# A change to a kernel

A Trainium2 kernel in raw Bass for eight cores. Each change is traced through the code before it is run; then its result is given, and at the end why.

## The inputs

From the reference program:

~~~python
D_MODEL = 1024
BATCH = 1
SEQ = 1024
DEPTH = 1
D_MIX = D_MODEL
CONV_WIDTH = D_MIX // 2
CONV_K = 3
ATTN_HEADS = 8
HEAD_DIM = 64
ATTN_WIDTH = ATTN_HEADS * HEAD_DIM
IDX_HEADS = 8
IDX_DIM = 64
TOPK_MAX = 256
Q_BLOCK = 128
GROUP_DIM = 64
N_GROUPS = D_MIX // GROUP_DIM
NORM_EPS = 1e-6
NEG_INF = -1e30
IN_SPLIT_SIZES = (CONV_WIDTH, CONV_WIDTH, CONV_WIDTH, CONV_WIDTH,
                  ATTN_WIDTH, ATTN_WIDTH, ATTN_WIDTH, ATTN_WIDTH,
                  IDX_HEADS * IDX_DIM, IDX_DIM, IDX_HEADS)
IN_COLS = sum(IN_SPLIT_SIZES)
kernel_name = "hybrid_shortconv_dsa_alibi_adaln"
_drawn_inputs = setup_inputs
def setup_inputs(seed: int = 0) -> dict:
    key = jax.random.key(seed)
    ks = jax.random.split(key, 12)
    f32 = jnp.float32
    x = jax.random.normal(ks[0], (BATCH, SEQ, D_MODEL), f32)
    c = jax.random.normal(ks[1], (BATCH, D_MODEL), f32)
    w_ada = jax.random.normal(ks[2], (DEPTH, D_MODEL, 3 * D_MODEL), f32) * (0.5 * D_MODEL ** -0.5)
    b_ada = jax.random.normal(ks[3], (DEPTH, 3 * D_MODEL), f32) * 0.02
    w_in = jax.random.normal(ks[4], (DEPTH, D_MODEL, IN_COLS), f32) * (D_MODEL ** -0.5)
    conv_w = jax.random.normal(ks[5], (DEPTH, CONV_K, CONV_WIDTH), f32) * (CONV_K ** -0.5)
    conv_b = jax.random.normal(ks[6], (DEPTH, CONV_WIDTH), f32) * 0.02
    idx_k_gain = 1.0 + 0.02 * jax.random.normal(ks[7], (DEPTH, IDX_DIM), f32)
    idx_k_bias = 0.02 * jax.random.normal(ks[8], (DEPTH, IDX_DIM), f32)
    mix_norm_gain = 1.0 + 0.02 * jax.random.normal(ks[9], (DEPTH, D_MIX), f32)
    w_out = jax.random.normal(ks[10], (DEPTH, D_MIX, D_MODEL), f32) * (D_MIX ** -0.5)
    final_gain = 1.0 + 0.02 * jax.random.normal(ks[11], (D_MODEL,), f32)
    return {"x": x, "c": c, "w_ada": w_ada, "b_ada": b_ada, "w_in": w_in,
            "conv_w": conv_w, "conv_b": conv_b, "idx_k_gain": idx_k_gain,
            "idx_k_bias": idx_k_bias, "mix_norm_gain": mix_norm_gain,
            "w_out": w_out, "final_gain": final_gain}
def setup_inputs(seed=0):
    import zlib
    import numpy as np
    out = dict(_drawn_inputs(seed))
    spreads = {}
    factors = {'conv_b': 8.0,
     'idx_k_gain': 4.777,
     'idx_k_bias': 5.523,
     'mix_norm_gain': 8.0,
     'final_gain': 2.824}
    for name, (base, spread) in spreads.items():
        noise = np.random.default_rng([zlib.crc32(name.encode()), seed]).standard_normal(out[name].shape)
        drawn = base * np.exp(spread * noise) if base else spread * noise
        out[name] = __import__('jax').numpy.asarray(drawn.astype(out[name].dtype))
    for name, factor in factors.items():
        out[name] = (out[name] * factor).astype(out[name].dtype)
    return out
~~~

## The kernel

This version passes the check below. Parts that the changes do not touch are left out, as marked.

~~~python
from contextlib import ExitStack
import concourse.bass as bass
from concourse import mybir
CORES = 8
P = 128
S = 1024
DM = 1024
KT = DM // P
NT = S // P
HALF = 512
HD = 64
HEADS = 8
PAIRS = HEADS // 2
GROUPS = HALF // HD
CT = HALF // P
# ... lines 16 to 24 left out
CW = P + HALO
COL = {"cb": 0, "cc": 512, "cx": 1024, "cz": 1536, "q": 2048, "k": 2560, "v": 3072, "az": 3584, "qi": 4096}
COL_KI = 4608
KIW = HD + HEADS
V_C, V_SCALE, V_SHIFT, V_CW, V_CB, V_GAIN, V_KG, V_KB, V_OWN, V_END = 0, 8, 16, 24, 36, 40, 48, 49, 50, 52
# ... lines 30 to 34 left out
ACT = mybir.ActivationFunctionType
# ... lines 36 to 47 stand in the diff
    with ExitStack() as ctx:
# ... lines 49 to 52 left out
        def sem(name):
            return ctx.enter_context(nc.semaphore(name))
        def region(*spec):
# ... lines 56 to 63 stand in the diff
        k_raw, k_sq, z_k, ki_s, qi2, qi_raw, _, over_first = region(
            ("k_raw", [P, S], F32), ("k_sq", [P, NT, HD], F32), ("z_k", [P, NT, HD], F32), ("ki_s", [P, S], F32R),
            ("qi2", [P, PAIRS, 2, 2, P], F32R), ("qi_raw", [P, S], F32), ("before_over", [P, S], F32),
# ... lines 67 to 75 left out
        _, wki_cat, wki_raw, wi_cat, centre, centre_gain = region(
            ("before_wki", [P, 6 * S], F32), ("wki_cat", [P, KT, P], F32R), ("wki_raw", [P, KT, KIW], F32),
            ("wi_cat", [P, KT, 2 * HEADS], F32R), ("centre", [P, 2, HD], F32), ("centre_gain", [P, P], F32))
        _, k2_raw, k2_hi = region(("before_k2", [P, 4 * S], F32), ("k2_raw", [P, SLAB], F32), ("k2_hi", [P, SLAB], F32R))
        _, k2_lo = region(("before_k2_lo", [P, 4 * S], F32), ("k2_lo", [P, SLAB], F32R))
        k_s = sb("k_s", [P, HEADS, S], F32R)
        (ring_raw,) = region(("ring_raw", [P, SLOTS, SLAB], F32))
        ring_lo = sb("ring_lo", [P, SLOTS, SLAB], F32R)
        ring_hi = sb("ring_hi", [P, SLOTS, SLAB], F32R)
        (h_raw,) = region(("h_raw", [P, KT, 2, CW], F32))
        h_own = sb("h_own", [P, KT, 2, CW], F32R)
# ... lines 87 to 90 left out
        (silu_row,) = region(("silu_row", [P, S], F32))
        z_gate = sb("z_gate", [P, 2, HALF], F32)
        ident = sb("ident", [P, P], F32)
        ones = sb("ones", [P, 1], F32)
        vec = sb("vec", [P, V_END], F32)
# ... lines 96 to 99 left out
        silu_c = sb("silu_c", [P, 3, KT], F32)
        half_gain = sb("half_gain", [P, KT], F32)
# ... lines 102 to 127 left out
        y_sq, y_c, o_raw, tap_out = row(late_a, 0), row(late_a, 4), row(late_a, 5), late_a[:, 3, HALF:HALF + P]
        b_v2, b_v = row(late_a, 3), late_a[:, 5, HALF:S]
        conv_in = late_b[:, 0:2, 0:4 * CW].rearrange("p t (a c n) -> p t a c n", a=2, c=2)
        final_gain, x_own, gate_part, gate_all = (rows2(late_b, r) for r in (0, 2, 4, 6))
        result, scaled, fin_sq = rows2(late_a, 0), rows2(late_a, 2), rows2(late_a, 4)
        ps_l = ps("ps_l", [P, 2, S])
        ps_p = ps("ps_p", [P, 2, HALF])
        ps_m = ps("ps_m", [P, 2, HALF])
        vec_in = sem("vec_in")
        x_loaded = [sem(f"x_loaded{i}") for i in range(KT)]
        ki_in = sem("ki_in")
# ... lines 139 to 142 left out
        late_in = sem("late_in")
        stored = [sem("stored0"), sem("stored1")]
        const_step = sem("const_step")
# ... lines 146 to 150 left out
        silu_spread = sem("silu_spread")
# ... lines 152 to 157 left out
        mod_made = sem("mod_made")
# ... lines 159 to 163 left out
        w_low = sem("w_low")
        w_used = sem("w_used")
# ... lines 166 to 169 left out
        centre_scaled = sem("centre_scaled")
        centre_turned = sem("centre_turned")
        centre_done = sem("centre_done")
# ... lines 173 to 176 left out
        ki_z = sem("ki_z")
        ki_turned = sem("ki_turned")
# ... lines 179 to 183 left out
        k_low = sem("k_low")
        qi_copied = sem("qi_copied")
# ... lines 186 to 200 left out
        gate_added = sem("gate_added")
# ... lines 202 to 209 left out
        u_made = sem("u_made")
# ... lines 211 to 216 left out
        selected = sem("selected")
# ... lines 218 to 225 left out
        var_done = sem("var_done")
# ... lines 227 to 234 stand in the diff
        fin_base = sem("fin_base")
# ... lines 236 to 238 left out
        silu_saved = sem("silu_saved")
        own_scaled = sem("own_scaled")
# ... lines 241 to 247 stand in the diff
        own_low = sem("own_low")
# ... lines 249 to 260 left out
        def loaded(name):
            if name in APART:
                return apart_in[APART.index(name)], 16
            i = PLACE[name]
            return w_loaded[i % SLOTS], 16 * (i // SLOTS + 1)
        def part(ring, name, **shape):
            form = "p (k n) -> p k n" if shape else None
            if name == "k2":
# ... lines 269 to 278 stand in the diff
        def in_halves(t):
            return t.rearrange("p (h n) -> p h n", h=2)
# ... lines 281 to 290 left out
        def cols(half):
            return slice(half * HALF, (half + 1) * HALF)
        def bank_of_v(t):
            return ps_m[:, t, :] if t < 2 else ps_l[:, (t - 2) % 4 // 2, cols(t % 2)]
        def doubled(t):
            return t.rearrange("p (g c n) -> p g c n", c=2, n=HD)
# ... lines 297 to 300 left out
        def groups(t):
            return t.rearrange("p (g n) -> p g n", n=HD)
# ... lines 303 to 306 left out
        def _(sp):
            sp.dma_start(vec[:], vecs).then_inc(vec_in, 16)
            def load_x(kt):
                sp.dma_start(x_in[:, kt, :], xt[:, kt, :]).then_inc(x_loaded[kt], 16)
            def load(name):
                i = PLACE[name]
                if i >= SLOTS:
                    before = STREAM[i - SLOTS]
                    if before in SPLIT:
                        sp.wait_ge(w_used, USED[before] + 1)
                    else:
                        sp.wait_ge(gate_added, int(before[1:]) + 1)
                sp.dma_start(ring_raw[:, i % SLOTS, :], stream[i]).then_inc(w_loaded[i % SLOTS], 16)
            def load_ada(a, kt):
# ... lines 321 to 341 stand in the diff
                sp.dma_start(wv_raw[:, 2 * i:2 * i + 2, :], w_v[:, 2 * i:2 * i + 2, :]).then_inc(v_in[i], 16)
            for name in STREAM[PLACE["k3"] + 1:]:
# ... lines 344 to 360 stand in the diff
            for h in range(2):
                sp.wait_ge(stored[h], 16)
        @block.gpsimd
        def _(pool):
            G = nc.gpsimd
# ... lines 366 to 383 left out
            def slab_low(name):
                pool.wait_ge(w_high, SPLIT[name] + 1)
                G.tensor_tensor(part(ring_lo, name), part(ring_raw, name), part(ring_hi, name).bitcast(F32),
                                ALU.subtract).then_inc(w_low, 1)
# ... lines 388 to 401 left out
            link(G.tensor_scalar(score[:], score[:], own[:, 0:1], NEG, ALU.is_lt, ALU.mult))
            G.affine_select(out=score[:, OWN:S], in_=score[:, OWN:S], compare_op=ALU.is_ge, fill=NEG, base=0,
                            pattern=[[-1, P]], channel_multiplier=1).then_inc(const_done, 1)
# ... lines 405 to 410 stand in the diff
                two = slice(2 * i, 2 * i + 2)
                G.tensor_tensor(wv_lo[:, two, :], wv_raw[:, two, :], wv_hi[:, two, :].bitcast(F32),
                                ALU.subtract).then_inc(wv_low, 1)
# ... lines 414 to 417 left out
            pool.wait_ge(v_mm, NT // 2)
            G.memset(gate_part, 0.0).then_inc(gate_cleared, 1)
            G.iota(neg_dist, pattern=[[HALF, 2], [1, HALF]], base=-OWN, channel_multiplier=-1,
                   allow_small_or_imprecise_dtypes=True).then_inc(dist_made, 1)
# ... lines 422 to 428 stand in the diff
                G.tensor_tensor(gate_part, gate_part, part(ring_raw, f"g{k}", k=2, n=HALF), ALU.add).then_inc(gate_added, 1)
# ... lines 430 to 460 left out
            slab_low("cc3")
            slab_low("cx3")
            conv_taps(1)
# ... lines 464 to 471 stand in the diff
            act.wait_ge(vec_in, 16)
            A.activation(silu_c[:, 0, :], vec[:, V_C:V_C + KT], ACT.Tanh, scale=0.5).then_inc(silu_tanh, 1)
            def square(kt):
                act.wait_ge(x_loaded[kt], 16)
                if kt >= 4:
                    act.wait_ge(x_summed, kt - 3)
                A.activation(sq[:, sq_slot(kt), :], x_in[:, kt, :], ACT.Square).then_inc(x_sq, 1)
            def scaled_high(kt):
                act.wait_ge(mod_made, kt + 1)
                A.activation(h_hi[:, kt, :], x_in[:, kt, :], ACT.Copy, scale=mod[:, 0, kt:kt + 1]).then_inc(h_high, 1)
            def slab_high(name):
                act.wait_ge(*loaded(name))
# ... lines 484 to 506 stand in the diff
            A.activation(root[:, 0, :], ps_m[:, 0, 0:NT], ACT.Sqrt, scale=1.0 / DM, bias=eps[:, 0:1]).then_inc(r_root, 1)
            act.wait_ge(r_spread, 1)
            A.activation(in_halves(r_all[:]), ps_m[:], ACT.Copy).then_inc(r_copied, 1)
# ... lines 510 to 513 left out
            def own_shifted(kt):
                if kt == 0:
                    act.wait_ge(own_scaled, 1)
                act.wait_ge(mod_made, KT + kt + 1)
                A.activation(h_raw[:, kt, 0, :], h_raw[:, kt, 0, :], ACT.Identity, scale=mod[:, 0, kt:kt + 1],
                             bias=mod[:, 1, kt:kt + 1]).then_inc(own_made, 1)
            def turned_high(dst, src, turned, done):
                for half in range(2):
                    act.wait_ge(turned, half + 1)
                    A.activation(dst[:, 2 * half:2 * half + 2, :, 0, :], two_pairs(src, half), ACT.Copy).then_inc(done, 1)
            def values_weight_high(i):
                act.wait_ge(v_in[i], 16)
# ... lines 526 to 549 stand in the diff
            act.wait_ge(ki_var, 1)
            A.activation(root_k[:, 0, :], kvar[:], ACT.Sqrt, scale=1.0 / HD, bias=eps[:, 0:1]).then_inc(ki_root, 1)
# ... lines 552 to 565 stand in the diff
                act.wait_ge(scored, i + 1)
                A.activation(bank_of_score(i), bank_of_score(i), ACT.Relu).then_inc(relu_done, 1)
# ... lines 568 to 576 left out
            def value_high(t):
                act.wait_ge(v_mm, t + 1)
                if t == 0:
                    act.wait_ge(rel_added, HEADS)
                A.activation(v_s[:, t, :, 0:HD], groups(bank_of_v(t)), ACT.Copy, scale=root[:, 1, t:t + 1]).then_inc(v_high, 1)
# ... lines 582 to 584 left out
            def gate_slab(k):
                act.wait_ge(*loaded(f"g{k}"))
                A.activation(part(ring_raw, f"g{k}"), part(ring_raw, f"g{k}"), ACT.Copy,
                             scale=silu_c[:, 2, k:k + 1]).then_inc(gate_scaled, 1)
# ... lines 589 to 604 left out
            slab_high("q1")
            slab_high("q2")
            act.wait_ge(w_used, USED["cb3"] + 1)
# ... lines 608 to 617 stand in the diff
            act.wait_ge(bv_summed, 1)
            A.activation(b_v2[0:2, :], ps_p[0:2, 0, :], ACT.Copy).then_inc(bv_taken, 1)
            slab_high("cx1")
# ... lines 621 to 640 left out
            def turned_p_high(h):
                for half in range(2):
                    act.wait_ge(p_turned, 2 * h + half + 1)
# ... lines 644 to 654 stand in the diff
                    last = A.activation(rs[:, 0, 1, h:h + 1], var[:, 1, h:h + 1], ACT.Sqrt, scale=1.0 / HD,
                                        bias=tiny[:, h:h + 1])
                last.then_inc(rs_root, 1)
            def conv_started(t):
                act.wait_ge(u_made, t + 1)
                A.activation(conv_t[:, t * P:(t + 1) * P], u[:, t * CW + 2:t * CW + 2 + P], ACT.Identity,
                             scale=vec[:, V_CW + 2 * CT + t:V_CW + 2 * CT + t + 1],
                             bias=vec[:, V_CB + t:V_CB + t + 1]).then_inc(conv_first, 1)
            for h in range(HEADS):
# ... lines 664 to 666 left out
                if h == 0:
                    slab_high("cc3")
                    slab_high("cx3")
                if h < 2:
# ... lines 671 to 698 stand in the diff
            act.wait_ge(fin_base, 1)
            act.wait_ge(fin_squared, 2)
            A.activation(fin[:, 3:4], fin[:, 1:2], ACT.Sqrt, scale=1.0 / DM, bias=fin[:, 2:3]).then_inc(fin_root, 1)
        @block.vector
        def _(dve):
# ... lines 704 to 715 left out
            def modulate(a, kt, silu):
                dve.wait_ge(ada_in[kt], 16 * (a + 1))
                V.tensor_tensor_reduce(ada[:, kt, :], ada[:, kt, :], silu, 1.0,
                                       vec[:, (V_SCALE, V_SHIFT)[a] + kt:(V_SCALE, V_SHIFT)[a] + kt + 1],
                                       ALU.mult, ALU.add, mod[:, a, kt:kt + 1]).then_inc(mod_made, 1)
            def sum_square(kt):
                dve.wait_ge(x_sq, kt + 1)
                if kt > 1:
                    dve.wait_ge(x_summed, kt - 1)
                V.tensor_tensor(sq[:, 0, :], sq[:, 0, :], sq[:, sq_slot(kt), :], ALU.add).then_inc(x_summed, 1)
            def scaled_low(kt):
                dve.wait_ge(h_high, kt + 1)
# ... lines 728 to 748 stand in the diff
            def keys_low(c):
# ... lines 750 to 753 left out
            def turned_low(dst, src, high, done):
                for half in range(2):
                    dve.wait_ge(high, half + 1)
                    two = slice(2 * half, 2 * half + 2)
                    V.tensor_tensor(dst[:, two, :, 1, :], two_pairs(src, half), dst[:, two, :, 0, :].bitcast(F32),
# ... lines 759 to 788 stand in the diff
            dve.wait_ge(ki_root, 1)
            link(V.reciprocal(root_k[:, 1, :], root_k[:, 0, :]))
            V.tensor_tensor(z_k[:], ki_parts(1), root_k[:, 1, :].unsqueeze(2).to_broadcast([P, NT, HD]),
                            ALU.mult).then_inc(ki_z, 1)
# ... lines 793 to 822 left out
            def queries_scaled():
                dve.wait_ge(w_used, USED["q3"] + 1)
                for half in range(2):
                    four = slice(4 * half, 4 * half + 4)
                    V.tensor_tensor(doubled(q_raw[:, half, :]),
# ... lines 828 to 838 stand in the diff
                link(V.tensor_scalar(junk[:], score[:], cand[:, 0:1].bitcast(F32), 0.0, ALU.is_ge, ALU.add,
# ... lines 840 to 889 left out
            def sum_out(pr):
# ... lines 891 to 903 left out
                for h in (2 * pr, 2 * pr + 1):
                    at = slice(h * HD, (h + 1) * HD)
# ... lines 906 to 908 left out
            def normalise(pr):
                dve.wait_ge(rs_root, pr + 2)
                two = slice(2 * pr, 2 * pr + 2)
                link(V.reciprocal(rs[:, 1, 1, two], rs[:, 0, 1, two]))
                for h in (2 * pr, 2 * pr + 1):
# ... lines 914 to 939 stand in the diff
                    dve.wait_ge(gate_spread, 1)
                    V.tensor_scalar(gate_all, ps_p[:], 1.0, None, ALU.mult).then_inc(gate_copied, 1)
# ... lines 942 to 945 left out
                    conv_norm()
# ... lines 947 to 958 stand in the diff
                dve.wait_ge(out_mm, h + 1)
                link(V.tensor_tensor(result[:, h, :], ps_p[:, h, :], gate_all[:, h, :], ALU.mult))
                V.tensor_tensor(result[:, h, :], result[:, h, :], x_own[:, h, :], ALU.add).then_inc(out_added, 1)
# ... lines 962 to 972 left out
        def _(pe):
            T = nc.tensor
            pe.wait_ge(const_step, 2)
            pe.wait_ge(silu_done, 1)
            for t in range(KT):
# ... lines 978 to 989 stand in the diff
                pe.wait_ge(h_low, kt + 1)
                for half in range(2):
                    dst = ps_l[:, 0, cols(half)]
# ... lines 993 to 996 left out
            def first_keys(c, kt):
                if kt == 0:
                    pe.wait_ge(w_low, SPLIT[f"k{c}"] + 1)
                    if c == 1:
                        pe.wait_ge(centre_done, 1)
                for half in range(2):
# ... lines 1003 to 1027 stand in the diff
                    last.then_inc(x_mm, 1)
            def keys_half(c, half, first=0, last=KT):
                for kt in range(first, last):
                    ins = keys(c, kt, half)
                if half == 1 and last == KT:
                    ins.then_inc(w_used, 1)
            def project_slab(group, i, dst):
                name = f"{group}{i}"
                pe.wait_ge(w_low, SPLIT[name] + 1)
                hi, lo = (part(r, name, k=2, n=HALF) for r in (ring_hi, ring_lo))
                for j in range(2):
                    kt = 2 * i + j
                    T.matmul(dst, own_tok(kt, 1), hi[:, j, :], start=(kt == 0), stop=False)
                    T.matmul(dst, own_tok(kt, 1), lo[:, j, :], start=False, stop=False)
                    last = T.matmul(dst, own_tok(kt, 0), hi[:, j, :], start=False, stop=(kt == KT - 1))
                last.then_inc(w_used, 1)
# ... lines 1044 to 1046 left out
            def turn(dst, src, n=4):
                for t in range(n):
                    last = T.transpose(dst[:, t * P:(t + 1) * P], src[:, t * P:(t + 1) * P], ident[:])
                return last
            def turn_heads(bank, src, half, done):
# ... lines 1052 to 1082 stand in the diff
                dst = ps_p[:, 1, 0:2 * HEADS]
# ... lines 1084 to 1095 stand in the diff
                    pe.wait_ge(k_low, 6)
                elif t == 2:
                    pe.wait_ge(rel_added, HEADS)
# ... lines 1099 to 1103 left out
                for i in range(3 * KT):
                    kt, (h, w) = i // 3, ((h_hi, wv_hi), (h_hi, wv_lo), (h_lo, wv_hi))[i % 3]
                    ins = T.matmul(dst, h[:, kt, tok], w[:, kt, :], start=(i == 0), stop=(i == 3 * KT - 1))
# ... lines 1107 to 1186 left out
            def weigh(h):
# ... lines 1188 to 1194 left out
                for kt in range(NT):
                    if kt % 4 == 0:
                        pe.wait_ge(pt_low, 2 * h + kt // 4 + 1)
                    for half in range(2):
                        last = T.matmul(dst, pt[:, h % 2, half, kt * P:(kt + 1) * P], v_s[:, kt, h, :],
# ... lines 1200 to 1217 stand in the diff
                    logits(h + 2)
# ... lines 1219 to 1230 left out
                if h == 4:
                    pe.wait_ge(gate_copied, 1)
                    pe.wait_ge(conv_tap, 2 * CT)
                    turn(ps_p[:, 1, :], conv_t).then_inc(conv_turned, 1)
                if h == 7:
                    pe.wait_ge(y_made, 1)
                    turn(ps_p[:, 0, :], y_c).then_inc(y_turned, 1)
            weigh(HEADS - 1)
            pe.wait_ge(y_made, 1 + 4)
            turn(ps_l[:, 1, 0:HALF], y_a, 2).then_inc(y_turned, 1)
            project_out(0)
            project_out(1)
            pe.wait_ge(y_made, 1 + 6)
# ... lines 1244 to 1252 stand in the diff
                project_out(KT - 1, [half])
def kernel(x, c, w_ada, b_ada, w_in, conv_w, conv_b, idx_k_gain, idx_k_bias, mix_norm_gain, w_out, final_gain):
# ... lines 1255 to 1261 left out
    x2, w, wa, wo = np.asarray(x)[0], tiles(np.asarray(w_in)[0]), tiles(np.asarray(w_ada)[0]), np.asarray(w_out)[0]
# ... lines 1263 to 1281 left out
    both = np.stack([wa_t[DM:2 * DM].reshape(KT, P, DM), wa_t[0:DM].reshape(KT, P, DM)])
# ... lines 1283 to 1293 left out
    for core in range(CORES):
# ... lines 1295 to 1299 left out
    ins = {n: nc.dram_tensor(n, a.shape, F32, kind="ExternalInput").ap() for n, a in maps[0].items()}
# ... lines 1301 to 1305 left out
~~~

## The check

Each version is built for the chip and then run in the instruction-level simulator with its race detector on. The run must end, and the outputs must be finite and agree with the reference within bounds. A version can fail by a data race, a semaphore race, a deadlock, NaN or inf, wrong values, a read of memory that it has not written, or a refusal by the build. The simulator fills memory that was never written with NaN and refuses most reads of bytes that still belong to an earlier tile.

## Change 1, to the kernel above

~~~diff
--- before.py
+++ after.py
@@ -36,12 +36,11 @@
 SLAB = 1024
 SLOTS = 5
 STREAM = (["k0", "k1"] + [f"qi{i}" for i in range(4)] + ["k3"]
-          + [f"{n}{i}" for n in ("az", "cz", "cb", "q", "g") for i in range(4)]
-          + [n for t in range(CT) for n in (f"cc{t}", f"cx{t}")]
-          + [f"g{i}" for i in range(4, KT)] + [f"wo{i}" for i in (0, 1, 2, 3, 4, 7)])
-APART = ["wo5", "wo6"]
+          + [f"{n}{i}" for n in ("az", "cz", "cb", "q") for i in range(4)] + [f"g{i}" for i in range(KT)]
+          + [n for t in range(CT) for n in (f"cc{t}", f"cx{t}")] + [f"wo{i}" for i in range(3)])
+APART = [f"wo{i}" for i in range(3, KT)]
 PLACE = {n: i for i, n in enumerate(STREAM + APART)}
-SPLIT = {n: i for i, n in enumerate([n for n in STREAM if n[0] not in "gw"] + [f"wo{i}" for i in range(KT)])}
+SPLIT = {n: i for i, n in enumerate(n for n in STREAM if n[0] not in "gw")}
 USED = {n: i for i, n in enumerate(["k0", "k1"] + [f"qi{i}" for i in range(4)] + ["k2"] + list(SPLIT)[6:])}
 TAKEN = {1: 0, 0: 1, 2: 2, 3: 3}
 def build(nc, xt, xo, vecs, w_ki, w_ada, w_v, w_k2, stream, gate_bias, fgain_in, out):
@@ -56,8 +55,7 @@
             with ExitStack() as st:
                 return [sb(name, shape, dt, st) for name, shape, dt in spec]
         late_b, late_a = region(("late_b", [P, KT, S], F32), ("late_a", [P, KT, S], F32))
-        _, yt_hi, yt_lo = region(("before_yt", [P, (2 * KT - 2) * S], F32), ("yt_hi", [P, KT, P], F32R),
-                                 ("yt_lo", [P, KT, P], F32R))
+        _, yt = region(("before_yt", [P, (2 * KT - 2) * S], F32), ("yt", [P, KT, P], F32))
         h_both = sb("h_both", [P, 2, KT, S], F32R)
         h_lo, h_hi = h_both[:, 0], h_both[:, 1]
         (x_in,) = region(("x_in", [P, KT, S], F32))
@@ -227,8 +225,7 @@
         rs_root = sem("rs_root")
         y_made = sem("y_made")
         y_turned = sem("y_turned")
-        y_high = sem("y_high")
-        y_low = sem("y_low")
+        y_ready = sem("y_ready")
         out_mm = sem("out_mm")
         out_added = sem("out_added")
         fin_squared = sem("fin_squared")
@@ -241,7 +238,7 @@
         k2_high = sem("k2_high")
         silu_moved = sem("silu_moved")
         k2_low = sem("k2_low")
-        apart_in = [sem("apart_in0"), sem("apart_in1")]
+        apart_in = [sem(f"apart_in{i}") for i in range(len(APART))]
         u_clear = sem("u_clear")
         own_made = sem("own_made")
         own_high = sem("own_high")
@@ -269,10 +266,9 @@
                 slab = (k2_raw if ring is ring_raw else k2_hi if ring is ring_hi else k2_lo)[:]
             elif name in APART:
                 at = APART.index(name)
-                if ring is ring_hi:
-                    return (h_lo[:, 4:6, HALF:S], h_hi[:, 0:2, HALF:S])[at]
-                r = (2, 6)[at]
-                return (late_b if ring is ring_raw else h_lo)[:, r:r + 2, HALF:S]
+                if at == 4:
+                    return late_a[:, KT - 1, :].rearrange("p (k n) -> p k n", k=2)
+                return (late_b[:, 2:4, HALF:S], late_b[:, 4:6, HALF:S], late_b[:, 6:8, HALF:S], late_a[:, 0:2, HALF:S])[at]
             else:
                 slab = ring[:, PLACE[name] % SLOTS, :]
             return slab.rearrange(form, **shape) if form else slab
@@ -321,21 +317,37 @@
                 if a == 1:
                     sp.wait_ge(mod_made, kt + 1)
                 sp.dma_start(ada[:, kt, :], w_ada[a, kt]).then_inc(ada_in[kt], 16)
+            sp.dma_start(wki_raw[:].rearrange("p k n -> p (k n)"), w_ki).then_inc(ki_in, 16)
+            load_ada(0, 0)
             load_x(0)
-            load_ada(0, 0)
-            sp.dma_start(wki_raw[:].rearrange("p k n -> p (k n)"), w_ki).then_inc(ki_in, 16)
             load("k0")
+            load_ada(0, 1)
             load_x(1)
-            load_ada(0, 1)
             load("k1")
-            for kt in range(2, KT):
-                load_x(kt)
-                load_ada(0, kt)
+            load_ada(0, 2)
+            load_x(2)
+            load_ada(0, 3)
+            load_x(3)
+            load_ada(0, 4)
+            load_ada(0, 5)
+            load_x(4)
+            load_ada(0, 6)
+            load_x(5)
+            load_ada(0, 7)
+            load_x(6)
+            load_x(7)
             sp.dma_start(k2_raw[:], w_k2).then_inc(k2_in, 16)
-            for kt in range(KT):
+            for kt in range(3):
                 load_ada(1, kt)
-            for i in range(4):
-                load(f"qi{i}")
+            load("qi0")
+            load_ada(1, 3)
+            load("qi1")
+            load_ada(1, 4)
+            load_ada(1, 5)
+            load("qi2")
+            load_ada(1, 6)
+            load_ada(1, 7)
+            load("qi3")
             load("k3")
             for i in range(4):
                 sp.wait_ge(mod_made, KT + i + 1)
@@ -344,17 +356,17 @@
                 if name == "g0":
                     sp.wait_ge(gate_cleared, 1)
                     sp.dma_start(gate_part[0:1], gate_bias.rearrange("(a h n) -> a h n", a=1, h=2)).then_inc(bias_in, 16)
-                if name == "cx2":
+                if name == "wo0":
                     sp.wait_ge(v_mm, NT)
+                    sp.wait_ge(selected, 1)
                     for at, apart in enumerate(APART):
                         sp.dma_start(part(ring_raw, apart), stream[PLACE[apart]].rearrange("p (k n) -> p k n", k=2)
                                      ).then_inc(apart_in[at], 16)
-                if name == "wo7":
-                    sp.wait_ge(u_made, CT)
-                    sp.dma_start(x_own, xo.rearrange("p (h n) -> p h n", h=2)).then_inc(late_in, 16)
-                    sp.dma_start(final_gain, fgain_in.rearrange("(a h n) -> a h n", a=1, h=2).to_broadcast([P, 2, HALF])
-                                 ).then_inc(late_in, 16)
                 load(name)
+            sp.wait_ge(u_made, CT)
+            sp.dma_start(x_own, xo.rearrange("p (h n) -> p h n", h=2)).then_inc(late_in, 16)
+            sp.dma_start(final_gain, fgain_in.rearrange("(a h n) -> a h n", a=1, h=2).to_broadcast([P, 2, HALF])
+                         ).then_inc(late_in, 16)
             for h in range(2):
                 sp.wait_ge(out_done, h + 1)
                 sp.dma_start(out[:, h * HALF:(h + 1) * HALF], scaled[:, h, :]).then_inc(stored[h], 16)
@@ -405,6 +417,8 @@
             pool.wait_ge(mod_made, KT + 4)
             for i in range(4):
                 slab_low(f"qi{i}")
+            pool.wait_ge(k2_high, 1)
+            G.tensor_tensor(k2_lo[:], k2_raw[:], k2_hi[:].bitcast(F32), ALU.subtract).then_inc(k2_low, 1)
             slab_low("k3")
             for i in range(4):
                 pool.wait_ge(wv_high, i + 1)
@@ -422,7 +436,7 @@
             for i in range(4):
                 slab_low(f"q{i}")
             pool.wait_ge(bias_in, 16)
-            for k in range(KT // 2):
+            for k in range(KT):
                 pool.wait_ge(gate_scaled, k + 1)
                 if k > 0:
                     pool.wait_ge(gate_added, k)
@@ -464,8 +478,6 @@
             for t in range(2, CT):
                 conv_product(t)
                 conv_taps(t)
-            for i in range(KT):
-                slab_low(f"wo{i}")
         @block.scalar
         def _(act):
             A = nc.scalar
@@ -484,23 +496,25 @@
                 A.activation(part(ring_hi, name), part(ring_raw, name), ACT.Copy).then_inc(w_high, 1)
             act.wait_ge(const_step, 1)
             A.activation(tiny[:, 0:1], eps[:], ACT.Sqrt)
-            square(0)
-            act.wait_ge(silu_spread, 1)
-            A.activation(in_halves(silu_row[:]), ps_m[:], ACT.Copy).then_inc(silu_saved, 1)
-            scaled_high(0)
             act.wait_ge(ki_in, 16)
             A.activation(wki_cat[:, :, 0:HD], wki_raw[:, :, 0:HD], ACT.Copy).then_inc(ki_w_high, 1)
             A.activation(wi_cat[:, :, 0:HEADS], wki_raw[:, :, HD:KIW], ACT.Copy).then_inc(ki_w_high, 1)
+            act.wait_ge(silu_spread, 1)
+            A.activation(in_halves(silu_row[:]), ps_m[:], ACT.Copy).then_inc(silu_saved, 1)
+            act.wait_ge(x_loaded[0], 16)
+            scaled_high(0)
             slab_high("k0")
+            square(0)
             square(1)
             scaled_high(1)
             slab_high("k1")
-            for kt in range(2, KT):
+            for kt in range(2, KT - 2):
                 square(kt)
-                if kt < 6:
-                    scaled_high(kt)
-            scaled_high(6)
-            scaled_high(7)
+                scaled_high(kt)
+            square(KT - 2)
+            square(KT - 1)
+            scaled_high(KT - 2)
+            scaled_high(KT - 1)
             act.wait_ge(k2_in, 16)
             A.activation(k2_hi[:], k2_raw[:], ACT.Copy).then_inc(k2_high, 1)
             act.wait_ge(x_mm, 1)
@@ -526,24 +540,27 @@
                 act.wait_ge(mod_made, KT + 4 + i + 1)
                 two = slice(2 * i, 2 * i + 2)
                 A.activation(wv_hi[:, two, :], wv_raw[:, two, :], ACT.Copy).then_inc(wv_high, 1)
-            for kt in range(3):
+            def own_halves_high(a):
+                act.wait_ge(own_made, 4 * a + 4)
+                four = slice(4 * a, 4 * a + 4)
+                A.activation(h_own[:, four, 1, :], h_raw[:, four, 0, :], ACT.Copy).then_inc(own_high, 1)
+            for kt in range(4):
                 own_shifted(kt)
             act.wait_ge(k_raw_made, 1)
             A.activation(ps_l[:, 0, :], silu_row[:], ACT.Copy).then_inc(silu_moved, 1)
-            own_shifted(3)
             slab_high("qi0")
+            own_halves_high(0)
             keys_high(1)
             slab_high("qi1")
             own_shifted(4)
             own_shifted(5)
+            slab_high("qi2")
             own_shifted(6)
             own_shifted(7)
-            act.wait_ge(own_made, KT)
-            A.activation(h_own[:, :, 1, :], h_raw[:, :, 0, :], ACT.Copy).then_inc(own_high, 1)
+            own_halves_high(1)
             A.activation(shift2[:, :, 0], mod[:, 1, :], ACT.Copy).then_inc(shift_high, 1)
             act.wait_ge(ki_bias, 1)
             A.activation(k_raw[0:HD, :], k_raw[0:HD, :], ACT.Identity, bias=b_ki[0:HD, 0:1]).then_inc(ki_copied, 1)
-            slab_high("qi2")
             act.wait_ge(ki_tok, 1)
             A.activation(k_sq[:], ki_parts(0), ACT.Square).then_inc(ki_sq, 1)
             slab_high("qi3")
@@ -552,14 +569,14 @@
             keys_high(0)
             slab_high("k3")
             values_weight_high(0)
+            act.wait_ge(w_used, USED["qi3"] + 1)
+            A.activation(doubled(qi_raw[:]), groups(ps_p[:, 0, :]).unsqueeze(2).to_broadcast([P, HEADS, 2, HD]),
+                         ACT.Copy).then_inc(qi_copied, 1)
             values_weight_high(1)
             act.wait_ge(ki_turned, 1)
             for half in range(2):
                 A.activation(ki_s[0:HD, cols(half)], ps_l[0:HD, 0, cols(half)], ACT.Identity,
                              bias=vec[0:HD, V_KB:V_KB + 1]).then_inc(ki_high, 1)
-            act.wait_ge(w_used, USED["qi3"] + 1)
-            A.activation(doubled(qi_raw[:]), groups(ps_p[:, 0, :]).unsqueeze(2).to_broadcast([P, HEADS, 2, HD]),
-                         ACT.Copy).then_inc(qi_copied, 1)
             values_weight_high(2)
             turned_high(qi2, ps_p, qi_turned, qi_high)
             for i in range(HEADS):
@@ -608,10 +625,12 @@
             A.activation(c_b[:], ps_p[:, 0, :], ACT.Copy).then_inc(cb_copied, 1)
             slab_high("q3")
             value_high(4)
-            for k in range(KT // 2):
+            for k in range(KT - 3):
+                gate_slab(k)
+            value_high(5)
+            for k in range(KT - 3, KT):
                 gate_slab(k)
             slab_high("cc0")
-            value_high(5)
             slab_high("cx0")
             slab_high("cc1")
             value_high(6)
@@ -644,11 +663,11 @@
                     if h >= 2:
                         act.wait_ge(pv_done, h - 1)
                     A.activation(pt[:, h % 2, 0, cols(half)], ps_l[:, 1, cols(half)], ACT.Copy).then_inc(pt_high, 1)
-            def mixed_high(n, first, last, bank):
+            def mixed(n, first, last, bank):
                 act.wait_ge(y_turned, n + 1)
                 for kt in range(first, last):
-                    A.activation(yt_hi[:, kt, :], bank[:, (kt - first) * P:(kt - first + 1) * P], ACT.Copy,
-                                 scale=half_gain[:, kt:kt + 1]).then_inc(y_high, 1)
+                    A.activation(yt[:, kt, :], bank[:, (kt - first) * P:(kt - first + 1) * P], ACT.Copy,
+                                 scale=half_gain[:, kt:kt + 1]).then_inc(y_ready, 1)
             def attention_root(pr):
                 act.wait_ge(var_done, 2 * (pr + 1) + (1 if pr >= 2 else 0))
                 for h in (2 * pr, 2 * pr + 1):
@@ -671,28 +690,17 @@
                     conv_copy(h + 2)
                 if h < CT:
                     conv_started(h)
-                if h == 3:
-                    slab_high("wo0")
-                    slab_high("wo1")
-                if h == 4:
-                    slab_high("wo2")
-                    slab_high("wo3")
-                if h == 5:
-                    slab_high("wo4")
-                    slab_high("wo5")
                 if h == 6:
                     act.wait_ge(var_done, 1 + 4)
                     A.activation(rs[:, 0, 0, :], var[:, 0, :], ACT.Sqrt, scale=1.0 / HD, bias=eps[:, 0:1]).then_inc(rs_root, 1)
                     attention_root(0)
                     attention_root(1)
-                    slab_high("wo6")
             attention_root(2)
-            mixed_high(0, 0, CT, ps_p[:, 0, :])
-            mixed_high(1, CT, CT + 2, ps_l[:, 1, 0:HALF])
-            slab_high("wo7")
+            mixed(0, 0, CT, ps_p[:, 0, :])
+            mixed(1, CT, CT + 2, ps_l[:, 1, 0:HALF])
             attention_root(3)
-            mixed_high(2, CT + 2, CT + 3, ps_l[:, 1, HALF:])
-            mixed_high(3, CT + 3, KT, ps_m[:, 0, :])
+            mixed(2, CT + 2, CT + 3, ps_l[:, 1, HALF:])
+            mixed(3, CT + 3, KT, ps_m[:, 0, :])
             for h in range(2):
                 act.wait_ge(out_added, h + 1)
                 A.activation(fin_sq[:, h, :], result[:, h, :], ACT.Square, accum_out=fin[:, h:h + 1]).then_inc(fin_squared, 1)
@@ -728,21 +736,29 @@
                 V.scalar_tensor_tensor(h_lo[:, kt, :], x_in[:, kt, :], mod[:, 0, kt:kt + 1], h_hi[:, kt, :].bitcast(F32),
                                        ALU.mult, ALU.subtract).then_inc(h_low, 1)
             silu_bank = ps_m[:].rearrange("p a n -> p (a n)")
+            dve.wait_ge(const_step, 7)
+            V.tensor_scalar(centre_gain[:], centre_gain[:], vec[:, V_KG:V_KG + 1], None, ALU.mult).then_inc(centre_scaled, 1)
             dve.wait_ge(silu_saved, 1)
             modulate(0, 0, silu_bank)
             scaled_low(0)
-            dve.wait_ge(const_step, 7)
-            V.tensor_scalar(centre_gain[:], centre_gain[:], vec[:, V_KG:V_KG + 1], None, ALU.mult).then_inc(centre_scaled, 1)
-            for kt in range(1, KT):
-                modulate(0, kt, silu_bank if kt < 6 else silu_row[:])
-                if kt < KT - 1:
-                    sum_square(kt)
+            dve.wait_ge(centre_turned, 1)
+            V.tensor_scalar(centre[:, 1, :], ps_p[:, 1, 0:HD], 1.0, None, ALU.mult).then_inc(centre_done, 1)
+            for kt in range(1, 4):
+                modulate(0, kt, silu_bank)
                 scaled_low(kt)
-                if kt == 3:
-                    dve.wait_ge(centre_turned, 1)
-                    V.tensor_scalar(centre[:, 1, :], ps_p[:, 1, 0:HD], 1.0, None, ALU.mult).then_inc(centre_done, 1)
-                if kt == KT - 2:
-                    sum_square(KT - 1)
+                sum_square(kt)
+            modulate(0, 4, silu_bank)
+            modulate(0, 5, silu_bank)
+            scaled_low(4)
+            sum_square(4)
+            modulate(0, 6, silu_bank)
+            scaled_low(5)
+            sum_square(5)
+            modulate(0, 7, silu_bank)
+            sum_square(6)
+            scaled_low(6)
+            sum_square(7)
+            scaled_low(7)
             def keys_scaled(c):
                 dve.wait_ge(w_used, USED[f"k{c}"] + 1)
                 V.tensor_tensor(bank_of_k(c), bank_of_k(c), in_halves(r_all[:]), ALU.mult).then_inc(k_scaled, 1)
@@ -759,30 +775,34 @@
                                     ALU.subtract).then_inc(done, 1)
             def shift(kt, silu=silu_row[:]):
                 modulate(1, kt, silu)
+            def own_halves_low(a):
+                dve.wait_ge(own_high, a + 1)
+                four = slice(4 * a, 4 * a + 4)
+                V.tensor_tensor(h_own[:, four, 0, :], h_raw[:, four, 0, :], h_own[:, four, 1, :].bitcast(F32),
+                                ALU.subtract).then_inc(own_low, 1)
             shift(0)
-            shift(1)
             dve.wait_ge(r_root, 1)
             V.reciprocal(root[:, 1, :], root[:, 0, :]).then_inc(r_inverse, 1)
-            dve.wait_ge(k2_high, 1)
-            V.tensor_tensor(k2_lo[:], k2_raw[:], k2_hi[:].bitcast(F32), ALU.subtract).then_inc(k2_low, 1)
+            shift(1)
             shift(2)
+            shift(3)
             dve.wait_ge(r_copied, 1)
             V.tensor_tensor(h_raw[:, :, 0, :], x_in[:, :, OWN - HALO:S],
                             r_all[:, OWN - HALO:S].unsqueeze(1).to_broadcast([P, KT, CW]), ALU.mult).then_inc(own_scaled, 1)
             dve.wait_ge(ki_mm, 1)
             dve.wait_ge(own_scaled, 1)
             V.tensor_tensor(k_raw[:], ps_l[:, 0, :], r_all[:], ALU.mult).then_inc(k_raw_made, 1)
-            shift(3)
             keys_scaled(1)
             dve.wait_ge(silu_moved, 1)
-            for kt in range(4, KT):
-                shift(kt, ps_l[:, 0, :])
+            shift(4, ps_l[:, 0, :])
+            shift(5, ps_l[:, 0, :])
             keys_low(1)
+            own_halves_low(0)
+            shift(6, ps_l[:, 0, :])
+            shift(7, ps_l[:, 0, :])
             dve.wait_ge(ki_bias_mm, 1)
             V.tensor_scalar(b_ki[0:HD, :], ps_l[0:HD, 0, 0:1], 1.0, None, ALU.mult).then_inc(ki_bias, 1)
-            dve.wait_ge(own_high, 1)
-            V.tensor_tensor(h_own[:, :, 0, :], h_raw[:, :, 0, :], h_own[:, :, 1, :].bitcast(F32),
-                            ALU.subtract).then_inc(own_low, 1)
+            own_halves_low(1)
             keys_scaled(0)
             dve.wait_ge(ki_sq, 1)
             V.tensor_reduce(kvar[:], k_sq[:], axis=mybir.AxisListType.X, op=ALU.add).then_inc(ki_var, 1)
@@ -828,11 +848,6 @@
                                     groups(ps_p[:, 1, :])[:, four, :].unsqueeze(2).to_broadcast([P, 4, 2, HD]),
                                     head_scale[:, four].unsqueeze(2).unsqueeze(3).to_broadcast([P, 4, 2, HD]),
                                     ALU.mult).then_inc(q_scaled, 1)
-            def gate_sum(k):
-                dve.wait_ge(*loaded(f"g{k}"))
-                dve.wait_ge(gate_added, k)
-                V.scalar_tensor_tensor(gate_part, part(ring_raw, f"g{k}", k=2, n=HALF), silu_c[:, 2, k:k + 1], gate_part,
-                                       ALU.mult, ALU.add).then_inc(gate_added, 1)
             link(V.memset(cand[:], 0))
             def bisect(i):
                 junk = over_first if i <= 2 else over
@@ -914,26 +929,14 @@
                     at = slice(h * HD, (h + 1) * HD)
                     V.scalar_tensor_tensor(y_a[:, at], o_raw[:, at], rs[:, 1, 1, h:h + 1], z_gate[:, 0, at], ALU.mult,
                                            ALU.mult).then_inc(y_made, 1)
-            def mixed_low(first, last, bank):
-                dve.wait_ge(y_high, last)
-                for kt in range(first, last):
-                    V.scalar_tensor_tensor(yt_lo[:, kt, :], bank[:, (kt - first) * P:(kt - first + 1) * P],
-                                           half_gain[:, kt:kt + 1], yt_hi[:, kt, :].bitcast(F32), ALU.mult,
-                                           ALU.subtract).then_inc(y_low, 1)
             value_low(7)
             turned_low(q2, ps_m, q_high, q_low)
             mask(0)
             mask(1)
-            gate_sum(4)
             for h in range(HEADS):
                 turned_p_low(h)
                 if h + 2 < HEADS:
                     mask(h + 2)
-                if h == 0:
-                    gate_sum(5)
-                if h == 1:
-                    gate_sum(6)
-                    gate_sum(7)
                 if h in (2, 4):
                     sum_out(h // 2 - 1)
                 if h == 3:
@@ -947,12 +950,8 @@
             normalise(0)
             normalise(1)
             normalise(2)
-            mixed_low(0, CT, ps_p[:, 0, :])
             sum_out(3)
-            mixed_low(CT, CT + 2, ps_l[:, 1, 0:HALF])
-            mixed_low(CT + 2, CT + 3, ps_l[:, 1, HALF:])
             normalise(3)
-            mixed_low(CT + 3, KT, ps_m[:, 0, :])
             dve.wait_ge(late_in, 32)
             dve.wait_ge(gate_copied, 1)
             for h in range(2):
@@ -978,12 +977,15 @@
                 last = T.matmul(ps_m[:, t // 4, t % 4 * P:(t % 4 + 1) * P], silu_c[:, 2, t:t + 1].to_broadcast([P, P]),
                                 ident[:], start=True, stop=True)
             last.then_inc(silu_spread, 1)
-            def keys(c, kt, half):
+            def keys(c, kt, half, parts=(0, 1)):
                 hi, lo = (part(r, f"k{c}", k=KT, n=P)[:, kt, :] for r in (ring_hi, ring_lo))
                 dst = bank_of_k(c)[:, half, :]
-                T.matmul(dst, hi, h_hi[:, kt, cols(half)], start=(kt == 0), stop=False)
-                T.matmul(dst, hi, h_lo[:, kt, cols(half)], start=False, stop=False)
-                return T.matmul(dst, lo, h_hi[:, kt, cols(half)], start=False, stop=(kt == KT - 1))
+                if 0 in parts:
+                    T.matmul(dst, hi, h_hi[:, kt, cols(half)], start=(kt == 0), stop=False)
+                    ins = T.matmul(dst, hi, h_lo[:, kt, cols(half)], start=False, stop=False)
+                if 1 in parts:
+                    ins = T.matmul(dst, lo, h_hi[:, kt, cols(half)], start=False, stop=(kt == KT - 1))
+                return ins
             def index_key(kt):
                 if kt == 0:
                     pe.wait_ge(ki_w_low, 1)
@@ -1003,25 +1005,21 @@
                     last = keys(c, kt, half)
                 if kt == KT - 1:
                     last.then_inc(w_used, 1)
+            pe.wait_ge(centre_scaled, 1)
+            T.transpose(ps_p[:, 1, 0:HD], centre_gain[0:HD, :], ident[0:HD, 0:HD]).then_inc(centre_turned, 1)
             for kt in range(KT):
                 index_key(kt)
                 first_keys(0, kt)
-                if kt == 0:
-                    pe.wait_ge(centre_scaled, 1)
-                    T.transpose(ps_p[:, 1, 0:HD], centre_gain[0:HD, :], ident[0:HD, 0:HD]).then_inc(centre_turned, 1)
                 if kt == KT - 1:
                     pe.wait_ge(r_inverse, 1)
                     for t in range(NT):
                         last = T.matmul(ps_m[:, t // 4, t % 4 * P:(t % 4 + 1) * P],
                                         root[:, 1, t:t + 1].to_broadcast([P, P]), ident[:], start=True, stop=True)
                     last.then_inc(r_spread, 1)
-                if kt == 1:
-                    first_keys(1, 0)
-                if kt >= 1:
-                    first_keys(1, kt)
-                if kt == 6:
+                first_keys(1, kt)
+                if kt == KT - 2:
                     pe.wait_ge(x_summed, KT - 1)
-                    pe.wait_ge(mod_made, 6)
+                    pe.wait_ge(mod_made, KT)
                     pe.wait_ge(silu_saved, 1)
                     for t in range(NT):
                         last = T.matmul(ps_m[:, 0, t:t + 1], sq[:, 0, t * P:(t + 1) * P], ones[:, 0:1], start=True, stop=True)
@@ -1052,31 +1050,32 @@
                 for h in range(4):
                     last = T.transpose(bank[:, half, h * P:(h + 1) * P], src[:, half, h * P:(h + 1) * P], ident[:])
                 last.then_inc(done, 1)
+            def keys_parts(c, half, which, first=0, last=KT):
+                for kt in range(first, last):
+                    ins = keys(c, kt, half, (which,))
+                return ins
             pe.wait_ge(r_copied, 1)
-            pe.wait_ge(k2_low, 1)
-            keys_half(2, 0)
-            keys_half(2, 1, 0, 2)
+            pe.wait_ge(k2_high, 1)
+            keys_parts(2, 0, 0)
+            keys_parts(2, 1, 0, 0, 4)
+            pe.wait_ge(own_low, 1)
+            pe.wait_ge(k_low, 2)
+            project_slab("qi", 0, ps_p[:, 0, :])
+            project_slab("qi", 1, ps_p[:, 0, :])
             pe.wait_ge(mod_made, 2 * KT)
             pe.wait_ge(k_raw_made, 1)
             for kt in range(KT):
                 last = T.matmul(ps_l[0:HD, 0, 0:1], wki_raw[:, kt, 0:HD], mod[:, 1, kt:kt + 1], start=(kt == 0),
                                 stop=(kt == KT - 1))
             last.then_inc(ki_bias_mm, 1)
-            keys_half(2, 1, 2, 4)
+            keys_parts(2, 1, 0, 4, 6)
+            pe.wait_ge(own_low, 2)
+            project_slab("qi", 2, ps_p[:, 0, :])
             pe.wait_ge(ki_copied, 1)
             for t in range(NT):
                 last = T.matmul(ps_l[:, 0, t * P:(t + 1) * P], k_raw[:, t * P:(t + 1) * P],
                                 centre[:].rearrange("p a n -> p (a n)"), start=True, stop=True)
             last.then_inc(ki_tok, 1)
-            pe.wait_ge(own_low, 1)
-            pe.wait_ge(k_low, 2)
-            project_slab("qi", 0, ps_p[:, 0, :])
-            project_slab("qi", 1, ps_p[:, 0, :])
-            project_slab("qi", 2, ps_p[:, 0, :])
-            pe.wait_ge(ki_z, 1)
-            for t in range(NT):
-                last = T.transpose(ps_l[0:HD, 0, t * P:(t + 1) * P], z_k[:, t, :], ident[:])
-            last.then_inc(ki_turned, 1)
             project_slab("qi", 3, ps_p[:, 0, :])
             pe.wait_ge(ki_w_low, 2)
             for kt in range(KT):
@@ -1084,12 +1083,19 @@
                 T.matmul(dst, own_tok(kt, 1), wi_cat[:, kt, :], start=(kt == 0), stop=False)
                 last = T.matmul(dst[:, 0:HEADS], own_tok(kt, 0), wi_cat[:, kt, 0:HEADS], start=False, stop=(kt == KT - 1))
             last.then_inc(wi_mm, 1)
-            keys_half(2, 1, 4, 5)
+            keys_parts(2, 1, 0, 6, 8)
+            pe.wait_ge(k2_low, 1)
+            keys_parts(2, 0, 1, 0, 4)
             pe.wait_ge(qi_copied, 1)
             turn_heads(ps_p, in_halves(qi_raw[:]), 0, qi_turned)
             pe.wait_ge(wi_taken, 1)
             turn_heads(ps_p, in_halves(qi_raw[:]), 1, qi_turned)
-            keys_half(2, 1, 5, KT)
+            pe.wait_ge(ki_z, 1)
+            for t in range(NT):
+                last = T.transpose(ps_l[0:HD, 0, t * P:(t + 1) * P], z_k[:, t, :], ident[:])
+            last.then_inc(ki_turned, 1)
+            keys_parts(2, 0, 1, 4, KT)
+            keys_parts(2, 1, 1).then_inc(w_used, 1)
             def value_passes(t):
                 if t == 0:
                     pe.wait_ge(wv_low, 4)
@@ -1200,18 +1206,13 @@
                                         start=(kt == 0 and half == 0), stop=(kt == NT - 1 and half == 1))
                 last.then_inc(pv_done, 1)
             def project_out(kt, halves=(0, 1)):
-                pe.wait_ge(w_low, SPLIT[f"wo{kt}"] + 1)
-                pe.wait_ge(y_low, max(kt + 1, CT))
-                hi, lo = (part(r, f"wo{kt}", k=2, n=HALF) for r in (ring_hi, ring_lo))
+                pe.wait_ge(*loaded(f"wo{kt}"))
+                pe.wait_ge(y_ready, kt + 1)
+                slab = part(ring_raw, f"wo{kt}", k=2, n=HALF)
                 for half in halves:
-                    dst = ps_p[:, half, :]
-                    T.matmul(dst, yt_hi[:, kt, :], hi[:, half, :], start=(kt == 0), stop=False)
-                    T.matmul(dst, yt_hi[:, kt, :], lo[:, half, :], start=False, stop=False)
-                    last = T.matmul(dst, yt_lo[:, kt, :], hi[:, half, :], start=False, stop=(kt == KT - 1))
+                    last = T.matmul(ps_p[:, half, :], yt[:, kt, :], slab[:, half, :], start=(kt == 0), stop=(kt == KT - 1))
                     if kt == KT - 1:
                         last.then_inc(out_mm, 1)
-                if kt < KT - 1 and halves[-1] == 1:
-                    last.then_inc(w_used, 1)
             for h in range(HEADS):
                 turn_p(h)
                 if h + 2 < HEADS:
@@ -1244,9 +1245,9 @@
             turn(ps_l[:, 1, HALF:], y_a[:, 2 * P:], 1).then_inc(y_turned, 1)
             project_out(2)
             project_out(CT - 1)
-            project_out(CT)
             pe.wait_ge(y_made, 1 + 8)
             turn(ps_m[:, 0, :], y_a[:, 3 * P:], 1).then_inc(y_turned, 1)
+            project_out(CT)
             project_out(CT + 1)
             for half in range(2):
                 project_out(KT - 2, [half])
~~~

### Trace

1. The diff in order.
- STREAM puts g0..g7 before the cc/cx slabs and ends at wo2. APART becomes wo3..wo7. SPLIT loses the wo names.
- `yt_hi`/`yt_lo` become one F32 `yt`; `y_high`/`y_low` become `y_ready`. `apart_in` has five semaphores.
- `part()` places the APART slabs at late_b rows 2:4, 4:6 and 6:8 (upper half), late_a rows 0:2 (upper half) and late_a row 7.
- SP: new load order, APART loads before wo0, x_own and final_gain last.
- Pool: takes over `k2_lo`, adds all eight g slabs, drops the wo lows.
- ACT: earlier wki work, split own halves, moved `qi_copied`, `mixed`.
- DVE: reordered modulation, split own halves, no gate sums, no `mixed_low`.
- PE: centre transpose first, k2 split into hi and lo parts, wo projected as plain F32.

2. Ring slots. g0..g7 are indices 23..30, cc0 is 31, cx3 is 38, wo0..wo2 are 39..41 (slots 4, 0, 1). cc0 follows g3, so it waits `gate_added` 4; cc2 (35) follows g7 and waits 8. wo0 follows cx1 (34) and waits on its `w_used`. `int(before[1:])` parses for every g name. Pool now does all eight adds, each after `gate_scaled, k + 1`, so the increments keep one writer in order. Slot reuse is covered by those waits.

3. USED. The list gives k0 0, k1 1, qi0..qi3 2..5, k2 6, k3 7. PE increments after k0, k1, the four qi slabs, then `keys_parts(2, 1, 1).then_inc(w_used, 1)`, which is the seventh. Counts agree.

4. Can the start lock up? DVE issues `centre_scaled` before any PE dependence; PE transposes it after the silu spread; DVE waits `centre_turned` after `scaled_low(0)`. PE at kt=0 then needs `w_low` 2 and `centre_done`. ACT reaches `slab_high("k1")` through `scaled_high(1)`, which needs `mod_made` 2, issued by DVE right after `centre_done`. That chain moves.

5. The ps_m silu bank is now read for all eight modulations. PE overwrites ps_m at kt=6 after `pe.wait_ge(mod_made, KT)`, that is 8, and `x_summed` 7. DVE issues `modulate(0, 7)` before the last sums, and `square(7)` waits only `x_summed` 4. The last trip therefore finishes, and the reads end before the overwrite.

6. Middle section. Shifts 4..7 read `ps_l[:, 0, :]`; PE writes the key bias there only after `mod_made` 16. qi0 and qi1 use kt 0..3 and wait `own_low` 1; qi2 and qi3 use 4..7 and wait `own_low` 2. ACT's first half waits `own_made` 4, the second 8. DVE reaches `own_halves_low(1)` after `ki_bias_mm`, which PE issues before asking for `own_low` 2. No cycle there.

7. k2. Hi parts wait `k2_high`; the accumulation in ps_m starts with part 0 at kt=0 and its lo parts come after `k2_low`. Pool writes `k2_lo` over `k2_raw`, after `k2_high` shows that ACT has read it. Pool's operands are SBUF only. `qi_copied` waits `w_used` 6, met by qi3 before PE waits on it. Legal and ordered.

8. APART destinations. `yt` is 1024 floats after fourteen rows, so late_a row 6; wo7 is row 7, disjoint. wo6 occupies the upper half of late_a rows 0:2, where `result` is placed by `rows2`, whose definition is left out. The owners of these bytes between `v_mm` and the tail are partly in left-out lines; SP adds `sp.wait_ge(selected, 1)`. Nothing printed shows an overlap.

9. Output operands. `yt` and the raw slab are both F32, as in the existing `k_raw` by `centre` matmul, and 512 columns fit one PSUM bank. Legal.

10. Now the waits that left with the old `project_out`. The removed line was `pe.wait_ge(y_low, max(kt + 1, CT))`; the new one is `pe.wait_ge(y_ready, kt + 1)`. For kt=0 the floor falls from 4 to 1. Why was there a floor of CT? The conv half is turned by `turn(ps_p[:, 0, :], y_c)`, and `mixed(0, 0, CT, ps_p[:, 0, :])` evacuates it in four activations:
- kt=0 reads columns 0:128, `y_ready` becomes 1;
- kt=1 reads 128:256, 2;
- kt=2 reads 256:384, 3;
- kt=3 reads 384:512, 4.

`project_out(0)` writes `ps_p[:, 0, :]`, all 512 columns of the same bank, with `start=(kt == 0)`. It may begin once `y_ready` is 1, while ACT still has three reads to make.

11. Does another wait close it? Before `project_out(0)` PE waits inside `weigh(HEADS - 1)`, then `y_made` 5, then `loaded("wo0")`. `y_made` 5 needs the conv result and `normalise` of pairs 0 and 1, which need `rs_root` up to 3. ACT increments those at h == 6, ahead of `mixed(0, ...)`. The pv and pt semaphores concern heads, whose ACT copies also precede `mixed`. `loaded("wo0")` is a DMA. None follows the kt=1..3 reads. `project_out(1)` waits 2, too late, as kt=0 has already written the bank.

12. Is the overlap harmless in hardware? The Trainium skill says that a TensorE write and a ScalarE read on one bank and quadrant at the same time raise a collision, and that matmuls do not wait for other engines without a semaphore. Here the bytes themselves also overlap: the start matmul replaces turned values that the kt=1..3 activations still need. The pair is unordered on every schedule.

13. The later banks. `mixed(1)` reads ps_l bank 2 upper-row columns, `mixed(3)` reads ps_m; `project_out` writes only ps_p, so those are not touched. ps_p half 1 was the conv turn bank, consumed before y_c was made.

14. Weighing: steps 2 to 9 give no failure from printed lines. Step 10 leaves PE's write to `ps_p[:, 0, :]` unordered with three ACT reads of it. The race detector should report this bank first; wrong values would be a consequence. The forecast is a data race.

Verdict before the run: it fails with a data race (chance of passing: 4 in 100).

### Result

The version failed with a data race.

~~~text
PsumBankConflict: PSUM bank conflict (core 0): PE WRITE(ps_p) and the earlier Activation READ(ps_p) both use PSUM bank 4, partitions 0-31, and nothing orders them: the earlier instruction is Activation instruction #161 and engine PE is only synchronized with Activation instructions through #158.
Prior Instruction I-773 : ACT Activation out=[dt.float32@yt_set+384:[[1024, 128], [1, 128]]] in=[dt.float32@ps_p_set+384:[[1024, 128], [1, 128]], 0, dt.float32@half_gain_set+3:[[8, 128], [1, 1]], 0] func=ActivationFunctionType.Copy  update:S[y_ready]++1
Current Instruction I-2547 :  PE Matmult wait:S[y_ready]>=1 out=[dt.float32@ps_p_set:[[1024, 128], [1, 512]]] in=[dt.float32@ring_raw_set+4096:[[5120, 128], [1, 512]], dt.float32@yt_set:[[1024, 128], [1, 128]]] start_tensor_calc=True stop_tensor_calc=False tile_size=(128, 128) tile_position=(0, 0) 
~~~

## Trying a fix

Step 10 found it. Activation #161 is the kt=3 read of `ps_p` at +384; PE, through `y_ready` 1, knows only #158, the kt=0 read. The write of PSUM bank 4 must wait for `y_ready` CT, which the dropped `max` supplied.

~~~diff
--- before.py
+++ after.py
@@ -1208,5 +1208,5 @@
             def project_out(kt, halves=(0, 1)):
                 pe.wait_ge(*loaded(f"wo{kt}"))
-                pe.wait_ge(y_ready, kt + 1)
+                pe.wait_ge(y_ready, max(kt + 1, CT))
                 slab = part(ring_raw, f"wo{kt}", k=2, n=HALF)
                 for half in halves:
~~~

With the floor at 4, all four reads of the turned conv half finish before `project_out(0)` writes the bank. `mixed(0, ...)` supplies those four counts without needing any projection, so no cycle arises; later thresholds stay at 5 to 8. The remaining risk is a hidden fault in the tail, likely around the APART slabs or `yt` over bytes whose owners are left out, or a missed output bound. These seem less likely than a pass. Chance of passing: 85 in 100.

The patched version passed the check.

The run confirms that `max(kt + 1, CT)` alone orders the write of the bank, and that no second fault showed behind it; the patched version was not run on a chip. The patch cures the fault and adds no more order than needed: only kt 0 to 2 wait higher. It gives up only an overlap of `project_out(0)` with the last three reads, which was never safe. The forecast's doubt about the APART slabs and `yt` was a guess at left-out lines, and the check did not bear it out.

## Why change 1 failed

Rule, from code and message: before a matmul writes a PSUM bank, PE's waits, directly or through another engine's waits, must cover every earlier access that another engine makes to that bank in the same quadrants, not only the matmul's own operand. Before change 1, `pe.wait_ge(y_low, max(kt + 1, CT))` did so: DVE raised `y_low` only after `y_high` 4, so the four ACT reads and the DVE reads had finished.

A chip could be harmed too: PE could overwrite values that ACT still needs, and the Trainium skill's PSUM page says that such an overlap raises a collision and gives wrong reads. Not run on a chip.

The trace in hindsight. Steps 10 to 12 decided it and hold: step 10 by the fallen floor, step 11 by closing the other waits, step 12 by the chip side. Step 7 put the k2 accumulation in `ps_m` although `bank_of_k` is left out; step 8 met the left-out `rows2`, and step 13's "consumed before y_c was made" rests on the left-out `conv_gate` lines. The patched version keeps the reordered start, the split k2 and the APART placements, so what steps 7, 8 and 13 took from left-out lines met no objection in the simulator.

To carry over. When a removed stage took a semaphore floor such as `max(kt + 1, CT)` with it, check whether the first matmul that restarts a PSUM bank still waits, directly or through another wait, for the last read of that bank, not only for its own operand.
